# Order of ScalarE work in the stick-breaking attention loop: score reads against splits of the previous step's weights

A Trainium2 kernel in raw Bass, reviewed for correctness before it was run.

## The reference

~~~python
import math
import jax, jax.numpy as jnp
from jax import lax
import numpy as np
D_MODEL = 1024
BATCH = 1
SEQ = 1024
DEPTH = 1
MEM_LEN = 256
SB_HEADS = 8
SB_HEAD_DIM = D_MODEL // 16
SB_WIDTH = SB_HEADS * SB_HEAD_DIM
SB_BLOCK = 128
RET_HEADS = 4
RET_QK_DIM = D_MODEL // 8
RET_V_DIM = 2 * RET_QK_DIM
RET_QK_WIDTH = RET_HEADS * RET_QK_DIM
RET_V_WIDTH = RET_HEADS * RET_V_DIM
RET_CHUNK = 128
ROPE_BASE = 10000.0
N_BRANCHES = 2
OFF_SB_Q = 0
OFF_SB_K = OFF_SB_Q + SB_WIDTH
OFF_SB_V = OFF_SB_K + SB_WIDTH
OFF_RET_Q = OFF_SB_V + SB_WIDTH
OFF_RET_K = OFF_RET_Q + RET_QK_WIDTH
OFF_RET_V = OFF_RET_K + RET_QK_WIDTH
OFF_RET_G = OFF_RET_V + RET_V_WIDTH
OFF_GATE = OFF_RET_G + RET_V_WIDTH
IN_WIDTH = OFF_GATE + N_BRANCHES * D_MODEL
MEM_HEADS = 4
MEM_HEAD_DIM = D_MODEL // MEM_HEADS
FFN_HIDDEN = -(-8 * D_MODEL // (3 * 256)) * 256
DN_ALPHA = (2.0 * DEPTH) ** 0.25
DN_BETA = (8.0 * DEPTH) ** -0.25
LN_EPS = 1e-5
kernel_name = "hybrid_stickbreak_retention_deepnorm"
def layer_norm(x, g, b):
    xf = x.astype(jnp.float32)
    mu = jnp.mean(xf, -1, keepdims=True)
    var = jnp.mean(jnp.square(xf - mu), -1, keepdims=True)
    return ((xf - mu) * lax.rsqrt(var + LN_EPS)).astype(x.dtype) * g + b
def head_norm(x):
    xf = x.astype(jnp.float32)
    mu = jnp.mean(xf, -1, keepdims=True)
    var = jnp.mean(jnp.square(xf - mu), -1, keepdims=True)
    return (xf - mu) * lax.rsqrt(var + LN_EPS)
def rotary(x):
    S, d = x.shape[1], x.shape[-1]
    half = d // 2
    inv = 1.0 / (ROPE_BASE ** (jnp.arange(half, dtype=jnp.float32) / half))
    ang = jnp.arange(S, dtype=jnp.float32)[:, None] * inv[None, :]
    cos = jnp.cos(ang)[None, :, None, :]
    sin = jnp.sin(ang)[None, :, None, :]
    xf = x.astype(jnp.float32)
    x1, x2 = xf[..., :half], xf[..., half:]
    return jnp.concatenate([x1 * cos - x2 * sin, x1 * sin + x2 * cos], -1).astype(x.dtype)
def stick_breaking_attention(q, k, v):
    B, S, H, d = q.shape
    nb = S // SB_BLOCK
    qb = (q.astype(jnp.float32) * (d ** -0.5)).reshape(B, nb, SB_BLOCK, H, d).transpose(1, 0, 3, 2, 4)
    kf = k.astype(jnp.float32).transpose(0, 2, 1, 3)
    vf = v.astype(jnp.float32).transpose(0, 2, 1, 3)
    key_pos = jnp.arange(S)
    def one_block(args):
        q_blk, blk = args
        q_pos = blk * SB_BLOCK + jnp.arange(SB_BLOCK)
        mask = key_pos[None, :] < q_pos[:, None]
        z = jnp.einsum('bhqd,bhkd->bhqk', q_blk, kf)
        log_beta = jax.nn.log_sigmoid(z)
        log_rem = jnp.where(mask, jax.nn.log_sigmoid(-z), 0.0)
        later = lax.cumsum(log_rem, axis=3, reverse=True) - log_rem
        w = jnp.where(mask, jnp.exp(log_beta + later), 0.0)
        return jnp.einsum('bhqk,bhkd->bhqd', w, vf)
    out = lax.map(one_block, (qb, jnp.arange(nb)))
    return out.transpose(1, 0, 3, 2, 4).reshape(B, S, H * d)
def retention(q, k, v):
    B, S, H, dk = q.shape
    dv = v.shape[-1]
    nc = S // RET_CHUNK
    log_gamma = jnp.log1p(-jnp.exp2(-5.0 - jnp.arange(H, dtype=jnp.float32)))
    qc = (q.astype(jnp.float32) * (dk ** -0.5)).reshape(B, nc, RET_CHUNK, H, dk)
    kc = k.astype(jnp.float32).reshape(B, nc, RET_CHUNK, H, dk)
    vc = v.astype(jnp.float32).reshape(B, nc, RET_CHUNK, H, dv)
    idx = jnp.arange(RET_CHUNK, dtype=jnp.float32)
    rel = idx[:, None] - idx[None, :]
    decay = jnp.where(rel[None] >= 0,
                      jnp.exp(log_gamma[:, None, None] * jnp.maximum(rel, 0.0)[None]), 0.0)
    scores = jnp.einsum('bnihd,bnjhd->bnhij', qc, kc) * decay
    inner = jnp.einsum('bnhij,bnjhe->bnihe', scores, vc)
    k_decay = jnp.exp(log_gamma[None, :] * (RET_CHUNK - 1.0 - idx)[:, None])
    chunk_kv = jnp.einsum('bnjhd,jh,bnjhe->nbhde', kc, k_decay, vc)
    chunk_decay = jnp.exp(log_gamma * RET_CHUNK)[None, :, None, None]
    def step(state, kv):
        return state * chunk_decay + kv, state
    _, states = lax.scan(step, jnp.zeros((B, H, dk, dv), jnp.float32), chunk_kv)
    q_decay = jnp.exp(log_gamma[None, :] * (idx + 1.0)[:, None])
    cross = jnp.einsum('bnihd,ih,nbhde->bnihe', qc, q_decay, states)
    return (inner + cross).reshape(B, S, H, dv)
def memory_cross_attention(x, mem, w_q, w_kv, w_o):
    B, S, _ = x.shape
    q = (x @ w_q).reshape(B, S, MEM_HEADS, MEM_HEAD_DIM)
    kv = (mem @ w_kv).reshape(B, MEM_LEN, 2, MEM_HEADS, MEM_HEAD_DIM)
    k, v = kv[:, :, 0], kv[:, :, 1]
    s = jnp.einsum('bshd,bmhd->bhsm', q.astype(jnp.float32), k.astype(jnp.float32)) * (MEM_HEAD_DIM ** -0.5)
    p = jax.nn.softmax(s, axis=-1)
    o = jnp.einsum('bhsm,bmhd->bshd', p, v.astype(jnp.float32)).reshape(B, S, D_MODEL)
    return o.astype(x.dtype) @ w_o
def setup_inputs(seed: int = 0) -> dict:
    key = jax.random.key(seed)
    ks = jax.random.split(key, 24)
    nrm = lambda k, shape: jax.random.normal(k, shape, jnp.float32)
    def dense(k, fan_in, fan_out, scale=1.0):
        return nrm(k, (DEPTH, fan_in, fan_out)) * (fan_in ** -0.5) * scale
    gain = lambda k: 1.0 + 0.02 * nrm(k, (DEPTH, D_MODEL))
    bias = lambda k, n: 0.02 * nrm(k, (DEPTH, n))
    col_scale = jnp.concatenate([
        jnp.ones((OFF_SB_V,), jnp.float32),
        jnp.full((SB_WIDTH,), DN_BETA, jnp.float32),
        jnp.ones((2 * RET_QK_WIDTH,), jnp.float32),
        jnp.full((RET_V_WIDTH,), DN_BETA, jnp.float32),
        jnp.ones((RET_V_WIDTH + N_BRANCHES * D_MODEL,), jnp.float32)])
    mem_kv_scale = jnp.concatenate([jnp.ones((D_MODEL,), jnp.float32),
                                    jnp.full((D_MODEL,), DN_BETA, jnp.float32)])
    return {
        "x": nrm(ks[0], (BATCH, SEQ, D_MODEL)),
        "mem": nrm(ks[1], (BATCH, MEM_LEN, D_MODEL)),
        "w_in": dense(ks[2], D_MODEL, IN_WIDTH) * col_scale,
        "b_gate": bias(ks[3], N_BRANCHES * D_MODEL),
        "w_sb_o": dense(ks[4], SB_WIDTH, D_MODEL),
        "w_ret_o": dense(ks[5], RET_V_WIDTH, D_MODEL),
        "w_mix_o": dense(ks[6], D_MODEL, D_MODEL, DN_BETA),
        "ln1_g": gain(ks[7]),
        "ln1_b": bias(ks[8], D_MODEL),
        "w_mem_q": dense(ks[9], D_MODEL, D_MODEL),
        "w_mem_kv": dense(ks[10], D_MODEL, 2 * D_MODEL) * mem_kv_scale,
        "w_mem_o": dense(ks[11], D_MODEL, D_MODEL, DN_BETA),
        "ln2_g": gain(ks[12]),
        "ln2_b": bias(ks[13], D_MODEL),
        "w_ffn_in": dense(ks[14], D_MODEL, 2 * FFN_HIDDEN, DN_BETA),
        "w_ffn_out": dense(ks[15], FFN_HIDDEN, D_MODEL, DN_BETA),
        "ln3_g": gain(ks[16]),
        "ln3_b": bias(ks[17], D_MODEL),
    }
def reference(x, mem, w_in, b_gate, w_sb_o, w_ret_o, w_mix_o, ln1_g, ln1_b,
              w_mem_q, w_mem_kv, w_mem_o, ln2_g, ln2_b, w_ffn_in, w_ffn_out, ln3_g, ln3_b):
    B, S, _ = x.shape
    for l in range(DEPTH):
        h = x @ w_in[l]
        sb_q = h[..., OFF_SB_Q:OFF_SB_K].reshape(B, S, SB_HEADS, SB_HEAD_DIM)
        sb_k = h[..., OFF_SB_K:OFF_SB_V].reshape(B, S, SB_HEADS, SB_HEAD_DIM)
        sb_v = h[..., OFF_SB_V:OFF_RET_Q].reshape(B, S, SB_HEADS, SB_HEAD_DIM)
        r_q = rotary(h[..., OFF_RET_Q:OFF_RET_K].reshape(B, S, RET_HEADS, RET_QK_DIM))
        r_k = rotary(h[..., OFF_RET_K:OFF_RET_V].reshape(B, S, RET_HEADS, RET_QK_DIM))
        r_v = h[..., OFF_RET_V:OFF_RET_G].reshape(B, S, RET_HEADS, RET_V_DIM)
        r_g = h[..., OFF_RET_G:OFF_GATE]
        gates = jax.nn.sigmoid(h[..., OFF_GATE:] + b_gate[l]).reshape(B, S, N_BRANCHES, D_MODEL)
        y_sb = stick_breaking_attention(sb_q, sb_k, sb_v).astype(x.dtype) @ w_sb_o[l]
        ret = head_norm(retention(r_q, r_k, r_v)).reshape(B, S, RET_V_WIDTH)
        y_ret = (jax.nn.silu(r_g) * ret.astype(x.dtype)) @ w_ret_o[l]
        mix = (gates[:, :, 0] * y_sb + gates[:, :, 1] * y_ret) @ w_mix_o[l]
        x = layer_norm(DN_ALPHA * x + mix, ln1_g[l], ln1_b[l])
        xa = memory_cross_attention(x, mem, w_mem_q[l], w_mem_kv[l], w_mem_o[l])
        x = layer_norm(DN_ALPHA * x + xa, ln2_g[l], ln2_b[l])
        f = x @ w_ffn_in[l]
        ff = (jax.nn.silu(f[..., :FFN_HIDDEN]) * f[..., FFN_HIDDEN:]) @ w_ffn_out[l]
        x = layer_norm(DN_ALPHA * x + ff, ln3_g[l], ln3_b[l])
    return x
_drawn_inputs = setup_inputs
def setup_inputs(seed=0):
    import zlib
    import numpy as np
    out = dict(_drawn_inputs(seed))
    spreads = {}
    factors = {'b_gate': 38.346,
     'ln1_g': 7.769,
     'ln1_b': 8.092,
     'ln2_g': 7.929,
     'ln2_b': 7.542,
     'ln3_g': 8.162,
     'ln3_b': 8.212}
    for name, (base, spread) in spreads.items():
        noise = np.random.default_rng([zlib.crc32(name.encode()), seed]).standard_normal(out[name].shape)
        drawn = base * np.exp(spread * noise) if base else spread * noise
        out[name] = __import__('jax').numpy.asarray(drawn.astype(out[name].dtype))
    for name, factor in factors.items():
        out[name] = (out[name] * factor).astype(out[name].dtype)
    return out
~~~

## The kernel before

This version passed the check below.

Parts that the change does not touch are left out, as marked.

~~~python
from contextlib import ExitStack
import numpy as np
import concourse.bass as bass
from concourse import mybir
ALU = mybir.AluOpType
ACT = mybir.ActivationFunctionType
F32 = mybir.dt.float32
F32R = mybir.dt.float32r
AX_X = mybir.AxisListType.X
P = 128
D = 1024
SEQ = 1024
HALF = 512
KT = D // P
MEM = 256
SB_HEADS, SB_DIM = 8, 64
SB_PAIRS = SB_HEADS // 2
SB_WIDTH = SB_HEADS * SB_DIM
RET_HEADS, RET_QK, RET_V = 4, 128, 256
RET_WIDTH = RET_HEADS * RET_V
MEM_HEADS, MEM_DIM = 4, 256
FFN = 2816
FFN_TILES = FFN // P
ALPHA = 2.0 ** 0.25
EPS = 1e-5
QT = SEQ // P
MASKED = -1e30
BLK_SB_Q, BLK_SB_K, BLK_SB_V = 0, 4, 8
BLK_RET_Q, BLK_RET_K, BLK_RET_V, BLK_RET_G = 12, 16, 20, 28
BLK_GATE_SB, BLK_GATE_RET = 36, 44
CH_RET, CH_GRET, CH_SB, CH_GSB, CH_MIX, CH_MEM, CH_MO, CH_FFN = 0, 24, 40, 55, 64, 80, 104, 120
SRC_MIX, SRC_MEM, SRC_MO, SRC_FFN = 64, 72, 96, 104
U_RET, U_GRET, U_SB, U_GSB, U_MIX, U_MEM, U_MO, U_FFN = 0, 40, 56, 60, 74, 90, 114, 130
RU, XU = 10, 6
QUART = KT // 2
A11, A12, S2, S1, S3, A22, S4, A21 = range(8)
PLAIN_FORMS = (A11, A21, A12, A22)
PLAIN = 2
FORM_LIST = [(p, i) for p in range(PLAIN) for i in PLAIN_FORMS] + [
    (p, i) for p in range(PLAIN, FFN_TILES) for i in range(7)]
FORMS = len(FORM_LIST)
FORM_AT = {form: f for f, form in enumerate(FORM_LIST)}
PLAIN_PRODUCTS = 8 * PLAIN
PRODUCTS = PLAIN_PRODUCTS + 7 * (FFN_TILES - PLAIN)
SUMS = (S1, S2, S3, S4)
RING = 4
ADDS = KT - 1
TILES_BESIDE = {10: (0,), 11: (1, 2), 12: (3,), 13: (4, 5), 14: (6,), 15: (7,)}
TURN_ORDER = (2, 3, 0, 1)
LOW_ON_PE = 9
QUARTER = 256
SLOTS, TURNS = 6, 3
FIRST_OUTS = 6
LAST_TILES = [range(k, min(k + 4, FFN_TILES)) for k in range(0, FFN_TILES, 4)]
ITEMS = 2 * FFN_TILES + len(LAST_TILES)
SECTIONS = ((0, 512), (512, 256), (768, 256))
TAIL_DVE, TAIL_CENTERS = 5, 3
TAIL_ORDER = (0, 1, 5, 2, 6, 3, 7, 4)
STEPS = SB_PAIRS * QT
EARLY = 3
# ... lines 61 to 64 left out
def layer_program(nc, xT, memT, stream8, params, rope, consts, ret_branch, mid_x, hidden_store, outT):
    ctx = ExitStack()
    with ctx:
        def sem(name):
            return ctx.enter_context(nc.semaphore(name))
        def sb(stack, name, shape, dt=F32):
            return stack.enter_context(nc.sbuf_tensor(name, shape, dt))
# ... lines 72 to 192 left out
        unit = ctx.enter_context(nc.psum_tensor("unit", [P, 2, SEQ], F32))
        aux = ctx.enter_context(nc.psum_tensor("aux", [P, 4, HALF], F32))
# ... lines 195 to 1060 left out
                for part in range(2):
                    if part:
                        pe.wait_ge(n2.total_split, 2 + s + 1)
                    for j, t in enumerate(((y_total_hi, y_total_lo)[part], (y_total_sq_hi, y_total_sq_lo)[part])):
                        if not part:
                            pe.wait_ge(n2.total_hi, 4 + 2 * s + j + 1)
                        x = pe.matmul(stat_bank(s, j), ln_ones[:], t[:, 0:n], start=part == 0, stop=part == 1,
                                      skip_group_check=True)
                x.then_inc(n2.sums_taken, 1)
            def out_product(bank, cols, m, w, r, k):
                hi, lo = (part[:, w] for part in out_weight(m))
                hh, hl = (part[:, cols] for part in h_parts(r))
                out = bank[:, 0:cols.stop - cols.start]
                pe.matmul(out, hi, hh, start=k == 0, stop=False, skip_group_check=True)
                pe.matmul(out, hi, hl, start=False, stop=False, skip_group_check=True)
                return pe.matmul(out, lo, hh, start=False, stop=k == FFN_TILES - 1, skip_group_check=True)
            for r in range(2 * FFN_TILES):
                hf, k = divmod(r, FFN_TILES)
                if hf and k == 12:
                    y_stats(0)
                outs = range(FIRST_OUTS if hf else KT)
                pe.wait_ge(w_hi_done, CH_FFN + FORMS + r + 1)
                pe.wait_ge(h_hi_done, r + 1)
                if k == 0:
                    pe.wait_ge(w_split, CH_FFN + FORMS + r + 1)
                    pe.wait_ge(h_split, r + 1)
                    for o in outs:
                        if r == 0 and o % 4 == 0:
                            for drained in (c11_done, c22_done, c21_done, c12_done, u3_held):
                                pe.wait_ge(drained, FFN_TILES - PLAIN - 1 + o // 4)
                        if hf:
                            pe.wait_ge(n2.summed, LOW_ON_PE + o + 1)
                        x = out_product(out_bank(o), slice(0, HALF), r, slice(o * P, (o + 1) * P), r, k)
                else:
                    (w_h, w_l), (hh, hl) = out_weight(r), h_parts(r)
                    for o in outs:
                        pe.matmul(out_bank(o)[:, 0:HALF], w_h[:, o * P:(o + 1) * P], hh, start=False, stop=False,
                                  skip_group_check=True)
                    pe.wait_ge(w_split, CH_FFN + FORMS + r + 1)
                    low = [(w_l, hh), (w_h, hl)]
                    if k == FFN_TILES - 1:
                        pe.wait_ge(h_split, r + 1)
                        for o in outs:
                            for part, (w, h) in enumerate(low):
                                x = pe.matmul(out_bank(o)[:, 0:HALF], w[:, o * P:(o + 1) * P], h, start=False,
                                              stop=part == 1, skip_group_check=True)
                            x.then_inc(unit_ready, 1)
                    else:
                        for part, (w, h) in enumerate(low):
                            if part:
                                pe.wait_ge(h_split, r + 1)
                            for o in outs:
                                x = pe.matmul(out_bank(o)[:, 0:HALF], w[:, o * P:(o + 1) * P], h, start=False, stop=False,
                                              skip_group_check=True)
                if k < FFN_TILES - 1:
                    x.then_inc(tile_done, 1)
            pe.wait_ge(n2.centered, 2 * KT + KT)
            for s in range(1, len(SECTIONS)):
                for g, ks in enumerate(LAST_TILES):
                    if s == 1:
                        pe.wait_ge(w_split, CH_FFN + FORMS + 2 * FFN_TILES + g + 1)
                    elif g == 2:
                        y_stats(1)
                    for k in ks:
                        for j in range(2):
                            if s == 2 and k == 0:
                                pe.wait_ge(n2.summed, LOW_ON_PE + KT + j + 1)
                            w0 = (k - ks[0]) * QUARTER + j * P
                            x = out_product(out_bank(FIRST_OUTS + j if s == 1 else j), section(s), 2 * FFN_TILES + g,
                                            slice(w0, w0 + P), FFN_TILES + k, k)
                            if k == FFN_TILES - 1:
                                x.then_inc(unit_ready, 1)
            y_stats(len(SECTIONS) - 1)
        @block.scalar
        def _(act):
            for k in range(KT):
                act.dma_start(acc[:, k, :], xT[k * P:(k + 1) * P, :]).then_inc(x_loaded[k], 16)
            for k in range(KT):
                act.wait_ge(x_loaded[k], 16)
                act.activation(x_hi[:, k, :], acc[:, k, :], ACT.Copy).then_inc(x_hi_done, 1)
            act.wait_ge(w_loaded[1], 16)
            act.wait_ge(w_hi_done, 1)
            act.activation(w_hi[1][:], w_raw[:, 1, :], ACT.Copy).then_inc(w_hi_done, 1)
            with act.Fori(0, RET_HEADS) as h:
                def ready(k):
                    act.wait_ge(unit_ready, h * RU + (U_RET + k + 1))
                for w in range(2):
                    act.wait_ge(rotated, h * 2 + w)
                    act.dma_start(rope_sb[:].rearrange("p a t -> p (a t)"),
                                  rope[bass.ds(h * 2 + w, 1)].rearrange("a p t -> p (a t)")).then_inc(rope_loaded, 16)
                    act.wait_ge(rotated, h * 2 + (w + 1))
                    act.activation((rq_hi, rk_hi)[w][:], tmp_a[:], ACT.Copy).then_inc(rot_hi, 1)
                ready(2)
                act.wait_ge(rot_split, h * 2 + 2)
                act.activation(tmp_a[:], unit[:, 0, :], ACT.Copy).then_inc(unit_drained[0], 1)
                ready(3)
                act.activation(tmp_b[:], unit[:, 1, :], ACT.Copy).then_inc(unit_drained[1], 1)
                ready(4)
                act.activation(rv_hi[:, :, 0:P], unit[:, 0, :].rearrange("p (b d) -> p b d", d=P), ACT.Copy
                               ).then_inc(rv_hi_done, 1)
                ready(5)
                act.activation(rv_hi[:, :, P:2 * P], unit[:, 1, :].rearrange("p (b d) -> p b d", d=P), ACT.Copy
                               ).then_inc(rv_hi_done, 1)
                def copy_output(hf):
                    ready(7 + hf)
                    act.activation(head_out(hf), unit[:, (7 + hf) % 2, :].rearrange("p (e t) -> p e t", e=2), ACT.Copy
                                   ).then_inc(ret_copied, 1)
                def square_output(hf):
                    if hf:
                        act.wait_ge(rt_added, h * 4 + 2)
                    act.activation(tmp_b[:], unit[:, (7 + hf) % 2, :], ACT.Square
                                   ).then_inc(unit_drained[(7 + hf) % 2], 1)
                def mean_square(hf):
                    act.wait_ge(norm_ready, h * 2 + (hf + 1))
                    act.wait_ge(r_rstd_ready, h * 2 + hf)
                    act.activation(r_mean2[:], aux[:, head_bank(hf, 0), :], ACT.Square).then_inc(r_mean_sq, 1)
                def root(hf):
                    act.wait_ge(r_var, h * 2 + (hf + 1))
                    act.activation(r_mean2[:], r_rstd[:], ACT.Sqrt).then_inc(r_std, 1)
                act.wait_ge(rz_ready, h * 10 + 1)
                act.activation(kt_hi[:].rearrange("p b d -> p (b d)"), aux[:, 2, :], ACT.Copy).then_inc(rp_hi_done, 1)
                for t in range(8):
                    if t == 2:
                        ready(6)
                        act.wait_ge(ret_gated, h * 2)
                        act.activation(silu_g[:, 0, :], unit[:, 0, :], ACT.Silu).then_inc(unit_drained[0], 1)
                        act.wait_ge(rz_ready, h * 10 + 4)
                        act.activation(state_hi[:], aux[:, 2, 0:RET_V], ACT.Copy).then_inc(rp_hi_done, 1)
                    n = (t // 4 + 1) * HALF - t * P
                    if n > P:
                        act.wait_ge(diag_masked, h * 8 + (t + 1))
                        act.wait_ge(rz_ready, h * 10 + ret_count(t))
                        act.activation(rp_hi[:, t % 2, P:n], aux[:, t % 2, P:n], ACT.Copy).then_inc(rp_hi_done, 1)
                    if t == 4:
                        copy_output(0)
                    if t == 5:
                        square_output(0)
                copy_output(1)
                square_output(1)
                mean_square(0)
                root(0)
                ready(9)
                act.activation(silu_g[:, 1, :], unit[:, 1, :], ACT.Silu).then_inc(unit_drained[1], 1)
                mean_square(1)
                root(1)
            for k in range(KT):
                act.wait_ge(ret_gated, max(k + 1, 2 * RET_HEADS - 2))
                act.activation(ret_hi[:, k, :], acc[:, k, :], ACT.Copy).then_inc(ret_hi_done, 1)
            def gate_of(n):
                j = n > 0
                act.wait_ge(unit_ready, U_GRET + (2 * n if j else 1))
                if n > 1:
                    act.wait_ge(unit_drained[0], U_GRET // 2 + n)
                act.activation(gate_ret[:, n % 2, :], unit[:, j, :], ACT.Sigmoid, bias=par[:, 56 + n:57 + n]
                               ).then_inc(unit_drained[j], 1)
            def save_branch(n):
                act.wait_ge(unit_drained[n == KT - 1], U_GRET // 2 + (KT if n == KT - 1 else n + 2))
                act.dma_start(ret_branch[n], acc[:, n, :]).then_inc(acc_saved, 16)
            gate_of(0)
            gate_of(1)
            for n in range(2, KT):
                gate_of(n)
                save_branch(n - 2)
            save_branch(KT - 2)
            save_branch(KT - 1)
            act.wait_ge(unit_ready, U_SB + 1)
            act.activation(sq_hi[0][:], unit[:, 0, :], ACT.Copy, scale=SB_DIM ** -0.5).then_inc(qk_hi, 1)
            act.wait_ge(unit_ready, U_SB + 2)
            act.activation(sk_hi[0][:], unit[:, 1, :], ACT.Copy).then_inc(qk_hi, 1)
            act.wait_ge(unit_ready, U_SB + 3)
            act.activation(vT[:], unit[:, 0, :], ACT.Copy).then_inc(unit_drained[0], 1)
            def read_z(g, hd):
                n = (g % QT + 1) * P
                act.wait_ge(z_masked, 2 * g + hd + 1)
                act.activation(beta[g % 2][:, hd, 0:n], unit[:, hd, 0:n], ACT.Sigmoid)
                act.activation(stick[:, hd, SEQ - n:SEQ], unit[:, hd, 0:n], ACT.Sigmoid, scale=-1.0).then_inc(z_read, 1)
            def split_w(g, hd):
                n = (g % QT + 1) * P
                act.wait_ge(wt_ready, 2 * g + hd + 1)
                act.activation(wT_hi[:, hd, 0:n // P, g % 2 * P:(g % 2 + 1) * P],
                               aux[:, 0:2, :].rearrange("p b t -> p (b t)")[:, 0:n].rearrange("p (b t) -> p b t", t=P),
                               ACT.Copy).then_inc(wt_hi, 1)
            def drain_fill(use):
                kind, c, hf = fill_use(use)
                act.wait_ge(fill_ready, use + 1)
                if kind == "gate":
                    n = c - CH_SB - 12
                    act.activation(gate_sb[:, n, half(hf)], aux[:, 3, :], ACT.Sigmoid, bias=par[:, 48 + n:49 + n]
                                   ).then_inc(fill_drained, 1)
                    return
                if kind == "v":
                    act.activation(vT[:, half(hf)], aux[:, 3, :], ACT.Copy).then_inc(fill_drained, 1)
                elif kind == "k":
                    act.activation(sk_hi[(use // 6 + 1) % 2][:, half(hf)], aux[:, 3, :], ACT.Copy).then_inc(fill_hi, 1)
                else:
                    act.activation(sq_hi[(use // 6 + 1) % 2][:, half(hf)], aux[:, 3, :], ACT.Copy, scale=SB_DIM ** -0.5
                                   ).then_inc(fill_hi, 1)
            act.wait_ge(acc_saved, 16 * KT)
            for g in range(STEPS + 1):
                p, qt = divmod(g, QT)
                if g:
                    split_w(g - 1, 0)
                if g < STEPS:
                    read_z(g, 0)
                if g:
                    split_w(g - 1, 1)
                if g < STEPS:
                    read_z(g, 1)
                    if qt < 2:
                        if p or qt == 0:
                            act.wait_ge(v_turned, v_count(p, qt))
                        else:
                            act.wait_ge(unit_ready, U_SB + 4)
                        act.activation(sv[p % 2][:, 8 * qt:8 * qt + 8, 0, :],
                                       unit[:, 1, half(1)].rearrange("p (t d) -> p t d", d=SB_DIM), ACT.Copy
                                       ).then_inc(sv_hi_done, 1)
                    if g in FILL_ENDS:
                        drain_fill(FILL_ENDS[g])
                if g and g % 2 == 0:
                    pair, two = (g - 1) // QT, (g - 1) % QT // 2
                    act.wait_ge(sbo_ready, g // 2)
                    for hd in range(2):
                        other = slice((1 - hd) * SB_DIM, (2 - hd) * SB_DIM)
                        act.activation(sb_out[hd * SB_DIM:(hd + 1) * SB_DIM, pair, two * 2 * P:(two + 1) * 2 * P],
                                       aux[other, 2, hd * 2 * P:(hd + 1) * 2 * P], ACT.Copy).then_inc(sbo_copied, 1)
            act.wait_ge(sbo_stored, 8 * SB_PAIRS)
            for n in range(KT):
                act.dma_start(acc[:, n, :], ret_branch[n]).then_inc(acc_back, 16)
            for k in range(4):
                act.wait_ge(sbo_stored, 8 * SB_PAIRS)
                act.activation(sbo_hi[:, k, :], sb_out[:, k, :], ACT.Copy).then_inc(sbo_hi_done, 1)
            for j in range(4):
                n = EARLY + j
                act.wait_ge(unit_ready, U_GSB + j + 1)
                act.activation(gate_late[:, j, :], unit[:, j % 2, :], ACT.Sigmoid, bias=par[:, 48 + n:49 + n]
                               ).then_inc(unit_drained[j % 2], 1)
            for hf in range(2):
                act.wait_ge(unit_ready, U_GSB + 5 + hf)
                act.activation(gate_late[:, 4, half(hf)], unit[:, hf, half(hf)], ACT.Sigmoid, bias=par[:, 55:56]
                               ).then_inc(unit_drained[hf], 1)
            def split_a(m, hf, k):
                act.activation(a_hi[hf][:, k, :], acc[:, k, half(hf)], ACT.Copy).then_inc(m.a_hi, 1)
            def single_hi(c):
                act.wait_ge(w_loaded[c % 2], (c // 2 + 1) * 16)
                act.wait_ge(chunk_started, c)
                act.activation(w_hi[c % 2][:], w_raw[:, c % 2, :], ACT.Copy).then_inc(w_hi_done, 1)
            def square_of(m, q):
                hf, n = divmod(q, KT)
                if q < LOW_ON_PE:
                    act.wait_ge(m.summed, q + 1)
                else:
                    act.wait_ge(unit_drained[q % 2], (U_MO if m is n2 else U_MIX) // 2 + q // 2 + 1)
                if q > 1:
                    act.wait_ge(m.square_added, ADDS * hf + (max(1, n - 2) if n > 1 else n - 1))
                act.activation(square[:, n % 2, :], acc[:, n, half(hf)], ACT.Square).then_inc(m.squared, 1)
            def total_hi_parts(m, hf):
                if hf:
                    act.wait_ge(m.sums_taken, hf)
                act.wait_ge(m.total_added, ADDS * (hf + 1))
                act.activation(total_hi[:], total, ACT.Copy).then_inc(m.total_hi, 1)
                act.wait_ge(m.square_added, ADDS * (hf + 1))
                act.activation(total_sq_hi[:], total_sq, ACT.Copy).then_inc(m.total_hi, 1)
            def mean_square(m, hf):
                act.wait_ge(m.sums_taken, hf + 1)
                if hf:
                    act.wait_ge(m.inverted, hf)
                act.activation(ln_mean2[:], aux[:, hf, :], ACT.Square).then_inc(m.mean_sq, 1)
            def root(m, hf):
                act.wait_ge(m.var, hf + 1)
                act.activation(ln_mean2[:], ln_var[:], ACT.Sqrt).then_inc(m.std, 1)
            def beside_residual(m, which, chunk, last_chunk, tile, others):
                for q in range(1, 2 * KT):
                    if chunk + q + 1 <= last_chunk:
                        single_hi(chunk + q + 1)
                    if q <= KT // 2:
                        split_a(m, 1, 2 * q - 2)
                        split_a(m, 1, 2 * q - 1)
                    if q == KT - 1:
                        act.activation(root_table[:, which:which + 1], one[:], ACT.Sqrt)
                    square_of(m, q - 1)
                    if q == KT + 1:
                        total_hi_parts(m, 0)
                    if q == KT + 2:
                        mean_square(m, 0)
                        root(m, 0)
                    for k in TILES_BESIDE.get(q - 2, ()):
                        tile(k)
                    if q in others:
                        others[q]()
            def normed_tile(q):
                hf, k = divmod(q, KT)
                act.wait_ge(n1.scaled, q + 1)
                act.activation(ln_t[:, q % 4, :], ln_t[:, q % 4, :], ACT.Identity, scale=par[:, k:k + 1],
                               bias=par[:, 8 + k:9 + k]).then_inc(n1.affine, 1)
                act.wait_ge(n1.affine, q + 1)
                act.activation(x_hi[:, k, half(hf)], ln_t[:, q % 4, :], ACT.Copy).then_inc(n1.hi, 1)
            for k in range(KT):
                act.wait_ge(branch_summed, k + 1)
                split_a(n1, 0, k)
            def load_memory():
                act.dma_start(mem_raw[:], memT.rearrange("(a p) t -> p a t", p=P)).then_inc(mem_loaded, 16)
            def split_memory():
                act.wait_ge(mem_loaded, 16)
                for k in range(0, KT, 4):
                    act.activation(mem_hi[:, k:k + 4, :], mem_raw[:, k:k + 4, :], ACT.Copy).then_inc(mem_hi_done, 4)
            beside_residual(n1, 0, CH_MIX, CH_MEM, normed_tile, {KT: load_memory, KT + 4: split_memory})
            def mem_unit(s):
                return unit[:, s, :].rearrange("p (a t) -> p a t", a=2)[:, :, 0:MEM]
            def keys(h, k):
                act.wait_ge(unit_ready, h * XU + k)
                act.activation(mk_hi[:], mem_unit(0), ACT.Copy, scale=-MEM_DIM ** -0.5).then_inc(mkq_hi, 1)
            def mem_values(h, k, s):
                act.wait_ge(unit_ready, h * XU + k)
                act.activation(mv_T[:], mem_unit(s), ACT.Copy).then_inc(unit_drained[s], 1)
            def queries_and_v(h, k):
                act.wait_ge(unit_ready, h * XU + k)
                act.activation(mq_hi[:, 0, :], unit[:, 0, :], ACT.Copy).then_inc(mkq_hi, 1)
                act.wait_ge(turn_ready, h * 3 + 4)
                act.activation(mv_hi[:], aux[:, 0:2, 0:MEM_DIM], ACT.Copy).then_inc(turn_hi, 1)
                act.wait_ge(unit_ready, h * XU + (k + 1))
                act.activation(mq_hi[:, 1, :], unit[:, 1, :], ACT.Copy).then_inc(mkq_hi, 1)
            def mem_head(h, more):
                base = U_MEM + 5
                def exponent(hf):
                    act.wait_ge(least_ready, h * 2 + (hf + 1))
                    for tt in range(4):
                        x = act.activation(prob[hf][:, tt, :], aux[:, 2 * hf + tt // 2, tt % 2 * MEM:(tt % 2 + 1) * MEM],
                                           ACT.Exp, scale=-1.0, bias=neg_max[hf][:, tt:tt + 1],
                                           accum_out=row_sum[hf][:, tt:tt + 1])
                    x.then_inc(exp_done, 1)
                def probabilities(hf):
                    act.wait_ge(inv_ready, h * 2 + (hf + 1))
                    for tt in range(4):
                        x = act.activation(prob[hf][:, tt, :], prob[hf][:, tt, :], ACT.Copy,
                                           scale=inv_sum[hf][:, tt:tt + 1])
                    x.then_inc(prob_ready, 1)
                def split_p(hf):
                    act.wait_ge(turn_ready, h * 3 + (hf + 2))
                    act.activation(pT_hi[hf][:], aux[:, 2 * hf:2 * hf + 2, :], ACT.Copy).then_inc(turn_hi, 1)
                def store_last(hf):
                    act.wait_ge(unit_ready, U_MO - 1 + hf)
                    if hf:
                        act.activation(acc[:, KT - 2:KT, half(1)], aux[:, 0:2, :], ACT.Copy).then_inc(last_stored, 1)
                    else:
                        for dt in range(2):
                            act.activation(acc[:, KT - 2 + dt, half(0)], unit[:, dt, half(1)], ACT.Copy
                                           ).then_inc(unit_drained[dt], 1)
                def store(hf, k):
                    if not more:
                        return store_last(hf)
                    act.wait_ge(unit_ready, h * XU + (base + k))
                    r = acc[:, bass.ds(h * 2, 2), hf * HALF:(hf + 1) * HALF]
                    act.activation(r, unit[:, k % 2, :].rearrange("p (a t) -> p a t", a=2), ACT.Copy
                                   ).then_inc(unit_drained[k % 2], 1)
                if not more:
                    act.wait_ge(unit_drained[1], U_MEM // 2 + 10)
                    for k in range(KT - 2):
                        split_a(n2, 0, k)
                exponent(0)
                probabilities(0)
                exponent(1)
                if more:
                    probabilities(1)
                if more:
                    keys(h, base)
                split_p(0)
                if more:
                    mem_values(h, base + 1, 1)
                split_p(1)
                store(0, 2 if more else 0)
                if not more:
                    for k in range(KT - 2, KT):
                        act.wait_ge(unit_drained[k % 2], U_MO // 2)
                        split_a(n2, 0, k)
                store(1, 3 if more else 1)
                if more:
                    queries_and_v(h, base + 4)
            normed_tile(KT - 2)
            single_hi(CH_MEM + 1)
            square_of(n1, 2 * KT - 1)
            total_hi_parts(n1, 1)
            single_hi(CH_MEM + 2)
            normed_tile(KT - 1)
            keys(0, U_MEM + 1)
            mean_square(n1, 1)
            single_hi(CH_MEM + 3)
            root(n1, 1)
            single_hi(CH_MEM + 4)
            mem_values(0, U_MEM + 2, 1)
            single_hi(CH_MEM + 5)
            for q in range(KT, 2 * KT):
                normed_tile(q)
            act.wait_ge(unit_ready, U_MEM + 3)
            act.activation(mq_hi[:, 0, :], unit[:, 0, :], ACT.Copy).then_inc(mkq_hi, 1)
            act.wait_ge(turn_ready, 1)
            act.activation(mv_hi[:], aux[:, 0:2, 0:MEM_DIM], ACT.Copy).then_inc(turn_hi, 1)
            act.wait_ge(unit_ready, U_MEM + 4)
            act.activation(mq_hi[:, 1, :], unit[:, 1, :], ACT.Copy).then_inc(mkq_hi, 1)
            with act.Fori(0, MEM_HEADS - 1) as h:
                mem_head(h, True)
            mem_head(MEM_HEADS - 1, False)
            act.wait_ge(last_stored, 1)
            def form_hi_part(f):
                p, i = FORM_LIST[f]
                if i in SUMS:
                    act.wait_ge(form_summed, 4 * (p - PLAIN) + SUMS.index(i) + 1)
# ... lines 1467 to 1660 left out
        def _(dve):
# ... lines 1662 to 1788 left out
            def scan(g, hd):
# ... lines 1790 to 1792 left out
                dve.tensor_tensor_scan(left[:, ::-1], left[:, ::-1], left[:, ::-1], 1.0, ALU.mult, ALU.bypass
                                       ).then_inc(stick_scanned, 1)
            def split_w(g, hd):
                n = (g % QT + 1) * P
                dve.wait_ge(wt_hi, 2 * g + hd + 1)
# ... lines 1798 to 1813 left out
            for g in range(STEPS + 1):
# ... lines 1815 to 1817 left out
                if g:
                    split_w(g - 1, 0)
                if g < STEPS:
                    scan(g, 0)
                if g:
                    split_w(g - 1, 1)
                if g < STEPS:
                    scan(g, 1)
# ... lines 1826 to 2247 left out
FILL_USE = (0, 0, 0, 1, 2, 3, 4, 5)
# ... lines 2249 to 2257 left out
FILL_ENDS = {8 * p + qt: 6 * p + FILL_USE[qt] for p in range(SB_PAIRS) for qt in range(2, QT)}
FILL_SPLITS = {8 * p + qt: CH_SB + 4 + 3 * p + j for p in range(SB_PAIRS) for j, qt in enumerate((2, 4, 6))}
FILLS = 6 * SB_PAIRS
# ... lines 2261 to 2304 left out
def kernel(x, mem, w_in, b_gate, w_sb_o, w_ret_o, w_mix_o, ln1_g, ln1_b, w_mem_q, w_mem_kv, w_mem_o, ln2_g, ln2_b,
# ... lines 2306 to 2322 left out
    args = [nc.dram_tensor(n, a.shape, mybir.dt.from_np(a.dtype), kind="ExternalInput").ap() for n, a in arrays.items()]
    args.append(nc.dram_tensor("outT", (D, SEQ), F32, kind="ExternalOutput").ap())
    for n, tiles in (("ret_branch", KT), ("mid_x", KT), ("hidden_store", FFN_TILES)):
        args.insert(-1, nc.dram_tensor(n, (tiles, P, SEQ), F32, kind="Internal").ap())
# ... lines 2327 to 2330 left out
~~~

## The change

The ScalarE stream in the stick-breaking loop now reads the first head's scores of step g before it splits the transposed weights of step g-1. Both splits then run back to back, followed by the second head's score read. The first head's sigmoids of step g no longer sit behind the transposes of step g-1, so the scan on VectorE can receive its input earlier. The set of instructions and all semaphore targets stay the same.

~~~diff
--- before.py
+++ after.py
@@ -1257,13 +1257,12 @@
                                    ).then_inc(fill_hi, 1)
             act.wait_ge(acc_saved, 16 * KT)
             for g in range(STEPS + 1):
                 p, qt = divmod(g, QT)
-                if g:
-                    split_w(g - 1, 0)
                 if g < STEPS:
                     read_z(g, 0)
                 if g:
+                    split_w(g - 1, 0)
                     split_w(g - 1, 1)
                 if g < STEPS:
                     read_z(g, 1)
                     if qt < 2:
~~~

## The check

The check is the build for the chip, then a run in the instruction-level simulator with its race detector on. The run must end, and the outputs must be finite and agree with the reference within bounds. The ways it can end:

A. it passes
B. a data race: two accesses to the same memory (SBUF, PSUM or DRAM) that nothing orders, a PSUM bank conflict among them
C. a semaphore race: a wait that different increments can meet, or an increment or clear that is not ordered with a wait and can change what the wait sees
D. deadlock or hang: instructions wait on each other for ever, whether the build finds the cycle, the simulator stops, or the run times out
E. NaN or inf turns up in an output or on the way
F. wrong values: finite, but they differ from the reference by more than the check allows
G. a read of memory that was never written or still holds another tile's data, or an access out of bounds
H. the build refuses the kernel: no space, an operand or instruction that the hardware rules do not allow, or a check of the builder such as low-precision accumulation
I. the chip stops the program with an error

## The review, before the run

The only edit is the ScalarE order for 1 <= g < STEPS. Before it was `split_w(g-1,0)`, `read_z(g,0)`, `split_w(g-1,1)`, `read_z(g,1)`. Now `read_z(g,0)` comes first. Trips g = 0 and g = STEPS are unchanged.

**Counts.** `z_read` still rises in the order (g,0), (g,1). `wt_hi` still rises in the order (g-1,0), (g-1,1). Each is incremented once per call, so targets of the form `2 * g + hd + 1` keep their meaning. No new semaphore race is visible.

**stick, the least trusted place.** `read_z(g,hd)` writes `stick[:, hd, SEQ - n:SEQ]`. This buffer is indexed by head only, with no `g % 2`. The ranges are right-aligned, so consecutive steps of one head always overlap: step 0 uses columns 896..1023, and step 1 uses 768..1023.

After the write, VectorE scans the range in place (`tensor_tensor_scan(left[:, ::-1], ...)`) and signals `stick_scanned`. A later instruction multiplies the scanned values with beta. PE transposes the product into aux banks 0 and 1, and `wt_ready` follows.

In the old order, `act.wait_ge(wt_ready, 2 * g + hd + 1)` inside `split_w(g-1,0)` stood before `read_z(g,0)`. That wait proved that scan, product and transpose of (g-1,0) were over, so stick[:,0] was free. It was an implicit write-after-read guard.

The only wait inside `read_z` is `act.wait_ge(z_masked, 2 * g + hd + 1)`. It says that scores (g,0) are in unit[:,0] and masked. Producing those scores requires that z(g-1,0) has been read out of PSUM, not that stick[:,0] has been consumed.

If VectorE does the masking, its program order may place scan(g-1,0) earlier. The product that reads stick after `stick_scanned` is still not covered if it runs on another engine. The semaphore suggests that it does, and GpSimd is the likely place. If PE adds the mask, even the scan is not covered.

Timing gives no guaranteed margin at n = 1024. ScalarE finishes `read_z(g-1,1)` in roughly 2 us, while the scan of head 0 takes about 1.1 us. A two-input GpSimd product takes roughly 2.2 us more (the Trainium skill, "GPSIMD Engine Reference", gives about 2.6 cycles per element). With no wait between them, the second sigmoid of `read_z(g,0)` could write stick[:,0] while the product of step g-1 still reads it. The first exposed trip is g = 1.

Head 1 stays guarded, because `read_z(g,1)` still follows `split_w(g-1,1)`.

**beta.** It is indexed `beta[g % 2]`, so `read_z(g,0)` overwrites step g-2. `split_w(g-2,0)` ran in trip g-1 and waited for that step's transposes. This is safe, and it makes beta look prepared for the reordering while stick is not.

**unit banks.** The PSUM reads remain behind `z_masked`, and reuse remains behind `z_read`. The sv copy from `unit[:, 1, half(1)]` keeps its place and its wait.

**aux banks 0 and 1, wT_hi.** Both heads share the aux banks, but head 0 is still split before head 1, each behind `wt_ready`. VectorE still waits for `wt_hi`.

**Deadlock.** VectorE runs `split_w(g-1,0)` before `scan(g,0)`, and that split waits for ScalarE, which now first waits for `z_masked` of (g,0). A cycle needs z(g,0) or its mask to come after work that depends on split (g-1,0), such as the transposes of (g-1,1) on PE. A pipelined PE stream issues scores earlier, so this is unlikely, though the lines are not shown.

**Shapes, dtypes, numerics.** No instruction changed, so there is no build risk. Corrupted stick values would stay finite and give wrong weights, but the race detector should report the unordered access first.

Passing needs an order hidden in the omitted code: for example, the product on VectorE ahead of the next mask.

A 0.11, B 0.75, C 0.01, D 0.06, E 0.01, F 0.04, G 0.01, H 0.005, I 0.005.

Forecast: B.

## The result

The version failed with a data race.

~~~text
RaceCondition: Single-core race (core 0)
WRITE(stick) without proper synchronization with prior op READ(stick) which is Pool instruction #94, but this WRITE is only synchronized with Pool instructions through #93.
Prior Instruction I-620 :  PL TensorTensor wait:S[stick_scanned]>=1 out=[dt.float32@beta0_set:[[2048, 128], [1, 128]]] in=[dt.float32@beta0_set:[[2048, 128], [1, 128]], dt.float32@stick_set+897:[[2050, 128], [1, 128]]] op=AluOpType.mult  update:S[w_ready]++1
Current Instruction I-10780 : ACT Activation out=[dt.float32@stick_set+768:[[2050, 128], [1, 256]]] in=[dt.float32@unit_set:[[2048, 128], [1, 256]], 0, -1, 0] func=ActivationFunctionType.Sigmoid  update:S[z_read]++1
~~~

## The repair

A later version passed the same check. Against the failing version:

~~~diff
--- before.py
+++ after.py
@@ -1226,18 +1226,20 @@
             act.wait_ge(unit_ready, U_SB + 1)
             act.activation(sq_hi[0][:], unit[:, 0, :], ACT.Copy, scale=SB_DIM ** -0.5).then_inc(qk_hi, 1)
             act.wait_ge(unit_ready, U_SB + 2)
             act.activation(sk_hi[0][:], unit[:, 1, :], ACT.Copy).then_inc(qk_hi, 1)
             act.wait_ge(unit_ready, U_SB + 3)
             act.activation(vT[:], unit[:, 0, :], ACT.Copy).then_inc(unit_drained[0], 1)
             def read_z(g, hd):
                 n = (g % QT + 1) * P
                 act.wait_ge(z_masked, 2 * g + hd + 1)
+                if g and hd == 0:
+                    act.wait_ge(w_ready, 2 * g - 1)
                 act.activation(beta[g % 2][:, hd, 0:n], unit[:, hd, 0:n], ACT.Sigmoid)
                 act.activation(stick[:, hd, SEQ - n:SEQ], unit[:, hd, 0:n], ACT.Sigmoid, scale=-1.0).then_inc(z_read, 1)
             def split_w(g, hd):
                 n = (g % QT + 1) * P
                 act.wait_ge(wt_ready, 2 * g + hd + 1)
                 act.activation(wT_hi[:, hd, 0:n // P, g % 2 * P:(g % 2 + 1) * P],
                                aux[:, 0:2, :].rearrange("p b t -> p (b t)")[:, 0:n].rearrange("p (b t) -> p b t", t=P),
                                ACT.Copy).then_inc(wt_hi, 1)
             def drain_fill(use):
~~~

## Why

**The fault.** The change moved `read_z(g, 0)` ahead of `split_w(g - 1, 0)` on ScalarE. `read_z` ends with a write to `stick[:, hd, SEQ - n:SEQ]`. That buffer is indexed by head and column but not by step parity, so step g overwrites columns that step g-1 wrote for the same head. The only wait in `read_z` was `act.wait_ge(z_masked, 2 * g + hd + 1)`, which concerns the scores in `unit` and not the readers of `stick`.

In the earlier order, `act.wait_ge(wt_ready, 2 * g + hd + 1)` inside `split_w(g - 1, 0)` ran first. The name and use of `wt_ready` indicate that it follows the transposes of the finished weights, and so the product that reads `stick`. The Tensor code is left out, but the earlier version passed with that order. The wait had a second duty that no line states.

**Reading the message.** The prior instruction is a Pool multiply of `beta0_set` with `stick_set+897`, 128 columns wide, written back into `beta0_set`.
- It waits for `stick_scanned` to reach 1 and increments `w_ready`. Width 128, `beta[0]` and the target 1 place it at head 0 of step 0.
- The row pitch of 2050 fits two heads of 1025 columns. The product reads columns 897 to 1024 of head 0, one to the right of the written range.

The current instruction is a Sigmoid with scale -1 that writes `stick_set+768`, 256 columns wide.
- That is columns 768 to 1023 of head 0 with n = 256, so `g % QT` is 1. The first such trip is g = 1.
- The two ranges share columns 897 to 1023.

The checker credits ScalarE with Pool instructions through #93, and the product is #94. No wait reached before the write covers the product.

**Why only head 0.** `read_z(g, 1)` still follows `split_w(g - 1, 1)`, so head 1 keeps its guard. The first sigmoid of `read_z(1, 0)` writes `beta[1]`, while the product uses `beta[0]`.

**The repair.** Two lines are added: `if g and hd == 0:` and `act.wait_ge(w_ready, 2 * g - 1)`. The Pool code is left out; if each product increments once, heads alternating, the product of (g-1, 0) has the count 2(g-1) + 0 + 1 = 2g - 1. At g = 1 the target is 1, which the named Pool instruction supplies through `update:S[w_ready]++1`. The product itself waited for `stick_scanned`, so the one wait also covers the scan.

This is a cure and not a silencing, because ScalarE now waits for the very reader that the message names. The new order is kept: the score read of head 0 waits for the product but no longer stands behind the `wt_ready` wait. The later version passed the same check. No other line differs.

The wait also stands in front of the `beta` sigmoid, which the message does not implicate. Placing it between the two activations may be enough (not run). Restoring the old order also removes the race, since the earlier version passed.

**Not settled.** The message stops at one pair, so it does not tell whether the in-place scan was unordered too. What Pool instruction #93 is, and which engine does the masking, is not shown.

## On a chip

It could do harm: the Trainium skill, "Trainium Architecture — The Big Picture", says the engines run independently and that unsynchronised access to the same memory is a real hazard, so Pool could multiply by fresh sigmoids in place of scanned products and give finite, wrong weights. Whether the timing on a chip would meet that window is not run.

## The review in hindsight

The review named the buffer, the head, the first trip and the letter. The deciding step was to ask what the moved `split_w` wait had been proving: "It was an implicit write-after-read guard." It then checked that the one wait left in `read_z`, on `z_masked`, speaks for `unit` and not for `stick`.

Comparing the indexing of the two written buffers supported this. `beta[g % 2]` has a second copy, while `stick[:, hd, ...]` has none. The guess that the product runs on GpSimd was inferred from `stick_scanned` and is confirmed by `PL TensorTensor` in the message.

One detail could not be seen in the printed code. The review gave the columns of the write, 896 to 1023 at step 0, correctly; the message adds that the product reads 897 to 1024. The overlap remains. The timing estimate was not needed, because the message complains of a missing synchronisation rather than of a measured overlap.

## What to carry to other kernels

When a change moves an instruction ahead of a wait, list everything that wait proved, not only what its name says. For each buffer the moved instruction writes, find the earlier readers and writers on every engine, those of the previous trip first, and the wait that covers each. A buffer without a step-parity index next to one that has it is a good first suspect. To restore order without losing the new schedule, consider a wait on a semaphore that the uncovered reader itself increments on completion; work its target out from the increments, and check that no other access is left uncovered and that the new wait closes no cycle.
